# A change to a kernel

A Trainium2 kernel in Tile. Each change is traced through the code before it is run; then its result is given, and at the end why.

## The inputs

From the reference program:

~~~python
D_MODEL = 4096
BATCH = 1
SEQ = 256
DEPTH = 1
D_MIX = D_MODEL
RWKV_W = D_MIX // 2
CONV_W = D_MIX - RWKV_W
HEAD_SIZE = 64
N_HEADS = RWKV_W // HEAD_SIZE
LORA_W = 96
LORA_A = 96
CONV_K = 31
NORM_EPS = 1e-6
LN_EPS = 1e-5
GN_EPS = 1e-5 * HEAD_SIZE
SHIFT_COLS = 3 * RWKV_W + LORA_W + LORA_A
IN_COLS = SHIFT_COLS + RWKV_W + 2 * CONV_W + CONV_W
kernel_name = "hybrid_rwkv7_conformer_parallel"
_first_inputs = setup_inputs
_narrow_inputs = setup_inputs
~~~

The reference program's inputs, by name, type and shape:

~~~text
x: float32 [1, 256, 4096]
norm_pre_g: float32 [4096]
w_in: float32 [4096, 14528]
mu_shift: float32 [6336]
w0: float32 [2048]
w_lora_up: float32 [96, 2048]
a0: float32 [2048]
a_lora_up: float32 [96, 2048]
k_k: float32 [2048]
k_a: float32 [2048]
r_k: float32 [32, 64]
lnx_g: float32 [2048]
lnx_b: float32 [2048]
conv_w: float32 [31, 2048]
conv_b: float32 [2048]
cln_g: float32 [2048]
cln_b: float32 [2048]
w_pw2: float32 [2048, 2048]
b_pw2: float32 [2048]
w_out: float32 [4096, 4096]
norm_post_g: float32 [4096]
~~~

## The kernel

This version passes the check below. Parts that the changes do not touch are left out, as marked.

~~~python
from contextlib import ExitStack
import numpy as np
import concourse.bass as bass
import concourse.tile as tile
from concourse import mybir
from concourse._compat import with_exitstack
F32 = mybir.dt.float32
F32R = mybir.dt.float32r
AF = mybir.ActivationFunctionType
ALU = mybir.AluOpType
AX = mybir.AxisListType
PSUM = bass.MemoryType.PSUM
DRAM = bass.MemoryType.DRAM
P = 128
T = 256
D = 4096
W = 2048
NK = D // P
LORA = 96
CK = 31
CH = 32
NCH = T // CH
BN = 512
KC = 2
COL = dict(r=0, k=2048, v=4096, low=6144, g=6336, gv=8384, gg=10432, gc=12480)
PT = 2
RL0 = (BN + 2 * LORA) // 2
WARM = 8
SLACK = 0.0
CREDIT = 1500.0
HI_LEAD, LO_LEAD = 4, 3
APART = 4
X_EVERY = 8
MANUAL = {mybir.EngineType.PE, mybir.EngineType.DVE, mybir.EngineType.Activation}
DECAY = float(np.exp(-0.5))
PV = {}
_o = 0
for _n, _w in (("mu", 48), ("w0", 16), ("a0", 16), ("k_k", 16), ("k_a", 16),
               ("r_k", 16), ("lnx_g", 16), ("lnx_b", 16), ("conv_b", 16), ("cln_g", 16),
               ("cln_b", 16), ("conv_w", 16 * CK)):
    PV[_n] = (_o, _o + _w)
    _o += _w
PV_N = _o
CS = {}
_o = 0
for _n, _w in (("ident", 128), ("mask", 128), ("mean", 128), ("rst", NCH * (CH + 1)),
               ("bones", 128), ("eye", 16 * CH)):
    CS[_n] = (_o, _o + _w)
    _o += _w
CS_N = _o
def constants():
    c = np.zeros((P, CS_N), np.float32)
    p = np.arange(P)
    a, b = CS["ident"]
    c[:, a:b] = np.eye(P)
    a, b = CS["mask"]
    s = (p % CH)[:, None]
    j = np.arange(CH)[None, :]
    c[:, a:b] = np.concatenate([j >= s, j > s, j > s, j >= s], axis=1)
    a, b = CS["bones"]
    c[:, a:b] = (p[:, None] // 64) == (p[None, :] // 64)
    a, b = CS["mean"]
    c[:, a:b] = 1.0 / W
    a, b = CS["rst"]
    c[:, a:b] = (np.arange(NCH * (CH + 1)) % (CH + 1) != 0)[None, :]
    a, b = CS["eye"]
    l = np.arange(16)[None, :, None] % 8
    k = np.arange(CH)[None, None, :]
    c[:, a:b] = (k == 4 * l + (p // 32)[:, None, None]).reshape(P, 16 * CH)
    return c
class Meter:
    def __init__(self, eng, cost):
        self.eng = eng
        self.cost = cost
        self.ns = 0.0
    def __getattr__(self, name):
        f = getattr(self.eng, name)
        def g(*args, **kw):
            self.ns += self.cost(name, args, kw)
            return f(*args, **kw)
        return g
def _free(ap):
    n = 1
    for d in ap.shape[1:]:
        n *= d
    return n
def dve_cost(name, args, kw):
    n = _free(kw["in_"] if "in_" in kw else (kw["out"] if "out" in kw else args[0]))
    if name == "reciprocal":
        return 6.3 * n + 70
    if name in ("memset", "tensor_copy"):
        return 0.53 * n + 70
    if name == "scalar_tensor_tensor":
        return 1.04 * n + 130
    return 1.04 * n + 70
_table = [None]
def act_cost(name, args, kw):
    t = kw["func"]
    ns = 0.0
    if t not in (AF.Copy, AF.Identity, AF.Square) and t != _table[0]:
        _table[0] = t
        ns = 1290.0
    ap = sum(not isinstance(kw.get(k, 1.0), float) for k in ("scale", "bias"))
    return 0.84 * _free(kw["out"]) + 90 + 93 * ap + ns
def pe_cost(name, args, kw):
    n = _free(args[0])
    if name == "transpose":
        return 55.0
    if args[1].dtype == F32R:
        return 0.417 * n + 3.0
    return max(1.69 * n, 80.0) if args[1].shape[0] == P else 45.0
class Side:
    def __init__(self, meters, turn):
        self.turn = turn
        self.lanes = {}
        self.meters = meters
        self.base = [-1e9] * len(meters)
    def add(self, lane, gen):
        self.lanes.setdefault(lane, []).append(gen)
    def one(self, lane):
        q = self.lanes.get(lane)
        while q:
            r = next(q[0], "end")
            if r == "end":
                q.pop(0)
                continue
            return r
        return "wait"
    def step(self):
        self.turn()
        pe = self.meters[-1].ns
        for i, m in enumerate(self.meters[:-1]):
            self.base[i] = max(self.base[i], pe - m.ns - CREDIT)
        room = lambda: all(m.ns + b < pe + SLACK for m, b in zip(self.meters[:-1], self.base))
        lanes = sorted(self.lanes)
        while lanes and room():
            lanes = [l for l in lanes if room() and self.one(l) == 0]
    def drain(self, cond):
        while cond():
            self.turn()
            if all([self.one(l) == "wait" for l in sorted(self.lanes)]):
                assert not cond()
    def busy(self):
        return any(self.lanes.values())
@with_exitstack
def hybrid(ctx: ExitStack, tc, a, out):
# ... lines 147 to 149 left out
    vec = Meter(nc.vector, dve_cost)
    pe = Meter(nc.tensor, pe_cost)
    one = ctx.enter_context(tc.tile_pool(name="one", bufs=1))
    wp = ctx.enter_context(tc.tile_pool(name="wp", bufs=3))
    xp = ctx.enter_context(tc.tile_pool(name="xp", bufs=1))
    cvp = ctx.enter_context(tc.tile_pool(name="cvp", bufs=1))
    ptp = ctx.enter_context(tc.tile_pool(name="ptp", bufs=2))
    dr = ctx.enter_context(tc.tile_pool(name="dr", bufs=1, space=DRAM))
    ps_acc = ctx.enter_context(tc.tile_pool(name="ps_acc", bufs=4, space=PSUM))
    ps_tp = ctx.enter_context(tc.tile_pool(name="ps_tp", bufs=2, space=PSUM))
    ps_ch = ctx.enter_context(tc.tile_pool(name="ps_ch", bufs=1, space=PSUM))
    c_dr = dr.tile([4, P, 2, 512], F32, name="c_dr")
    y_dr = dr.tile([8, P, 512], F32, name="y_dr")
    sgc_dr = dr.tile([4, P, 1024], F32, name="sgc_dr")
    rec_dr = dr.tile([2, NCH, P, 4, 4, P], F32, name="rec_dr")
    bv_dr = dr.tile([8, P, 512], F32, name="bv_dr")
    n_dr = dr.tile([8, 4, 8, CH, CH], F32, name="n_dr")
    x_dr = dr.tile([8, 4, 8, CH, CH], F32, name="x_dr")
    cst = one.tile([P, CS["bones"][0]], F32, name="cst")
    pv = one.tile([P, PV_N], F32, name="pv")
    mlow = one.tile([LORA, 2], F32, name="mlow")
    def cs(n):
        return cst[:, CS[n][0]:CS[n][1]]
    def par(n, i):
        return pv[:, PV[n][0] + i:PV[n][0] + i + 1]
    omu = one.tile([P, 48], F32, name="omu")
    oka = one.tile([P, 16], F32, name="oka")
    omlow = one.tile([LORA, 2], F32, name="omlow")
    eps = one.tile([P, 3], F32, name="eps")
    rstd = one.tile([P, 2], F32, name="rstd")
    ss2 = one.tile([P, 2, D // BN], F32, name="ss2")
    lowh = one.tile([LORA, 2, T], F32R, name="lowh")
    lowl = one.tile([LORA, 2, T], F32R, name="lowl")
    bones = one.tile([P, P], F32R, name="bones")
    csum = one.tile([P, T], F32, name="csum")
    ident = cs("ident")
    def load_params():
        nc.sync.dma_start(out=cst, in_=a["cst"][:, 0:CS["bones"][0]])
        rw["bones"] = rw["pool"].tile([P, P], F32, name="c_sq", bufs=1)
        nc.sync.dma_start(out=rw["bones"], in_=a["cst"][:, CS["bones"][0]:CS["bones"][1]])
        nc.sync.dma_start(out=pv, in_=a["pv"])
        nc.sync.dma_start(out=mlow, in_=a["mlow"])
    def derive_params():
        hi_of(bones, rw["bones"])
        mu0, mu1 = PV["mu"]
        vec.tensor_scalar(out=omu, in0=pv[:, mu0:mu1], scalar1=-1.0, scalar2=1.0, op0=ALU.mult, op1=ALU.add)
        k0, k1 = PV["k_a"]
        vec.tensor_scalar(out=oka, in0=pv[:, k0:k1], scalar1=-1.0, scalar2=1.0, op0=ALU.mult, op1=ALU.add)
        vec.tensor_scalar(out=omlow, in0=mlow, scalar1=-1.0, scalar2=1.0, op0=ALU.mult, op1=ALU.add)
    def turn():
        tpn[0] -= tpf[0]
        tpf[0] = 0
    side = Side((vec, sca, pe), turn)
    st = {}
    rw = {}
# ... lines 205 to 207 left out
    def tp_get(shape):
        tpn[0] += 1
        return ps_tp.tile(shape, F32, name="tp")
    def tp_put():
        tpf[0] += 1
    ptn = [0]
    def pt_get(shape):
        ptn[0] += 1
        return ptp.tile(shape, F32, name="pt")
    def pt_put():
        ptn[0] -= 1
    def pt_wait():
        while ptn[0] >= PT:
            yield "wait"
    def tp_wait():
        while tpn[0] >= 2:
            yield "wait"
    def hi_of(hi, src):
        act(out=hi, in_=src, func=AF.Copy)
    def lo_of(lo, src, hi):
        vec.tensor_tensor(out=lo, in0=src, in1=hi.bitcast(F32), op=ALU.subtract)
    xT_v = a["xT"].rearrange("(kt p) t -> p kt t", p=P)
    xk_v = a["x"].rearrange("(tt p) d -> p tt d", p=P)
    XTAG = ["c_ar", "c_q", "c_bkt", "c_uv"]
    def x_load(i):
        if i < 4:
            st["xc"] = rw["pool"].tile([P, 4, T + 1], F32, name=XTAG[i], bufs=1)
        elif i % 2 == 0:
            st["xc"] = rw["pool"].tile([P, 8, T + 1], F32, name="c_st", bufs=2)
        o = 4 * (i % 2) if i > 3 else 0
        t = st["xc"][:, o:o + 4, :]
        if i == 0:
            for k in range(KC):
                (nc.sync if k else nc.scalar).dma_start(out=t[:, k, :], in_=xT_v[:, k, :])
                load(0, k)
            for k in range(KC):
                load(1, k)
            nc.sync.dma_start(out=t[:, KC:4, :], in_=xT_v[:, KC:4, :])
        else:
            nc.sync.dma_start(out=t, in_=xT_v[:, 4 * i:4 * i + 4, :])
        st["xr", i] = t
    def x_hi(kt):
        act(out=st["lh"][:, kt, :], in_=st["xr", kt // 4][:, kt % 4, 0:T], func=AF.Identity, scale=st["xr", kt // 4][:, kt % 4, T:T + 1])
    def x_lo(kt):
        vec.scalar_tensor_tensor(out=st["ll"][:, kt, :], in0=st["xr", kt // 4][:, kt % 4, 0:T], scalar=st["xr", kt // 4][:, kt % 4, T:T + 1],
                                 in1=st["lh"][:, kt, :].bitcast(F32), op0=ALU.mult, op1=ALU.subtract)
    def x_rows(i):
        t = rw["pool"].tile([P, D // 4], F32, name=("c_y", "t_bk")[i % 2], bufs=1)
        nc.sync.dma_start(out=t, in_=xk_v[:, i // 4, (i % 4) * (D // 4):(i % 4 + 1) * (D // 4)])
        st["xs", i] = t
    def x_sq(i):
        t = st["xs", i]
        act(out=t, in_=t, func=AF.Square, accum_out=ss2[:, i // 4, i % 4:i % 4 + 1])
    def job_rstd():
        s1 = one.tile([P, 2], F32, name="s1")
        vec.tensor_reduce(out=s1, in_=ss2[:, :, 0:4], axis=AX.X, op=ALU.add)
        yield
        act(out=s1, in_=s1, func=AF.Sqrt, scale=1.0 / D, bias=eps[:, 0:1])
        yield
        vec.reciprocal(out=rstd, in_=s1)
        st["rstd"] = True
        yield
    def job_low(pl):
        lowT = rw["pool"].tile([LORA, 2, T], F32, name="t_0", bufs=1)
        yield from tp_wait()
        tp = tp_get([P, 2, T])
        for i in range(2):
            for tt in range(2):
                pe.transpose(tp[0:LORA, i, tt * P:(tt + 1) * P], pl[:, tt, i * LORA:(i + 1) * LORA], ident)
        yield
        for i in range(2):
            act(out=lowT[:, i, :], in_=tp[0:LORA, i, :], func=AF.Identity, scale=omlow[:, i:i + 1])
        yield
        for i in range(2):
# ... lines 282 to 291 left out
        yield
        rw["low"] = True
    MUO = dict(r=0, k=16, v=32)
    def transposes(tp, src, half):
        for q in range(2):
            for tt in range(2):
                c0 = (half * 2 + q) * P
                pe.transpose(tp[:, q, tt * P:(tt + 1) * P], src[:, tt, c0:c0 + P], ident)
    def job_shift(kind, g, pt):
        rp = rw["pool"]
        for half in range(2):
            u = 2 * g + half
            while u >= 2 and not rw.get(("prepd", u - 2)):
                yield "wait"
            dst = rp.tile([P, 2 * T], F32, name="s_" + kind, bufs=2)
# ... lines 307 to 312 left out
            for q in range(2):
                act(out=dv[:, q, :], in_=tp[:, q, :], func=AF.Identity, scale=omu[:, m + q:m + q + 1])
            yield
            for q in range(2):
                vec.scalar_tensor_tensor(out=dv[:, q, 1:], in0=tp[:, q, 0:T - 1], scalar=par("mu", m + q),
                                         in1=dv[:, q, 1:], op0=ALU.mult, op1=ALU.add)
            tp_put()
# ... lines 320 to 323 left out
    HS = [slice(0, 64), slice(64, 128)]
    BS = [slice(0, 32), slice(64, 96)]
    KS = [slice(32, 64), slice(96, 128)]
    VR = (BS, KS)
    UR = (KS, BS)
    DIAG = ((0, 0), (1, 1), (1, 0), (0, 1))
    C1 = CH + 1
    def e2(x):
        return x.rearrange("p (g e) t -> p g e t", e=2)
    def c3(x):
        return x[:, 0:512].rearrange("p (c t) -> p c t", t=CH)
    def hold(t):
        vec.memset(t, 0.0)
    def crossed(out, in_):
        nc.gpsimd.dma_start(out=out[HS[0]], in_=in_[HS[0]])
        for q in range(2):
            nc.gpsimd.dma_start(out=out[HS[1], q * T:(q + 1) * T], in_=in_[HS[1], (1 - q) * T:(2 - q) * T])
    def head_sums(src, tag):
        rp = rw["pool"]
        hi = rp.tile([P, 512], F32R, name="t_1", bufs=1)
        hi_of(hi, src)
        yield
        lo = rp.tile([P, 512], F32R, name=tag, bufs=1)
# ... lines 347 to 350 left out
        sums = tp_get([P, 512])
        pe.matmul(sums, bones, hi, start=True, stop=False)
        pe.matmul(sums, bones, lo, start=False, stop=True)
        yield
        return sums
    def job_prep(u):
        rp = rw["pool"]
        lw = rp.tile([LORA, 2, T], F32, name="t_bk", bufs=1)
# ... lines 359 to 364 left out
        lwh = rp.tile([LORA, 2, T], F32R, name="t_0", bufs=1)
        lwl = rp.tile([LORA, 2, T], F32R, name="t_1", bufs=1)
# ... lines 367 to 370 left out
        sw = rp.tile([P, 16, C1], F32, name="t_sw", bufs=1)
        vec.memset(sw[:, :, 0:1], 0.0)
        av = rp.tile([P, 512], F32, name="t_a", bufs=1)
        for i in range(2):
            yield from tp_wait()
            z = tp_get([P, 2, T])
            for q in range(2):
                qc = slice(q * P, (q + 1) * P)
                pe.matmul(z[:, q, :], lwh[:, i, qc], lowh[:, i, :], start=True, stop=False)
                pe.matmul(z[:, q, :], lwh[:, i, qc], lowl[:, i, :], start=False, stop=False)
                pe.matmul(z[:, q, :], lwl[:, i, qc], lowh[:, i, :], start=False, stop=True)
            yield
            for q in range(2):
                if i == 0:
                    act(out=sw[:, q * 8:(q + 1) * 8, 1:C1], in_=z[:, q, :].rearrange("p (c t) -> p c t", t=CH),
                        func=AF.Sigmoid, bias=par("w0", u * 2 + q))
                else:
                    act(out=av[:, q * T:(q + 1) * T], in_=z[:, q, :], func=AF.Sigmoid, bias=par("a0", u * 2 + q))
            tp_put()
        yield
        pi_ = rp.tile([P, 16, C1], F32, name="t_pi", bufs=1)
        for q in range(2):
            vec.tensor_tensor_scan(out=pi_[:, q * 8:(q + 1) * 8, :].rearrange("p c t -> p (c t)"),
                                   data0=cs("rst"),
                                   data1=sw[:, q * 8:(q + 1) * 8, :].rearrange("p c t -> p (c t)"),
                                   initial=0.0, op0=ALU.mult, op1=ALU.add)
            yield 0
        while not all((k, u) in rw for k in "krv"):
            yield "wait"
        ks, rs, vs = (rw[(k, u)] for k in "krv")
        ksv = ks.rearrange("p (q t) -> p q t", q=2)
        rsv = rs.rearrange("p (q t) -> p q t", q=2)
        t0 = rp.tile([P, 512], F32, name="t_0", bufs=1)
        t0v = t0.rearrange("p (q t) -> p q t", q=2)
        for q in range(2):
            act(out=t0v[:, q, :], in_=ksv[:, q, :], func=AF.Square, scale=par("k_k", u * 2 + q))
        yield
        pt_ = rp.tile([P, 16, C1], F32, name="t_sw", bufs=1)
        act(out=pt_, in_=pi_, func=AF.Exp, scale=-DECAY)
        yield
        act(out=pi_, in_=pi_, func=AF.Exp, scale=DECAY)
        sp = yield from head_sums(t0, "t_bk")
        t1 = rp.tile([P, 512], F32, name="t_1", bufs=1)
        act(out=t1, in_=sp, func=AF.Sqrt)
        tp_put()
        yield
        vec.tensor_scalar(out=t1, in0=t1, scalar1=1e-12, scalar2=None, op0=ALU.max)
        for q in range(4):
            vec.reciprocal(out=t1[:, q * P:(q + 1) * P], in_=t1[:, q * P:(q + 1) * P])
            yield 0
        kkn = rp.tile([P, 512], F32, name="t_0", bufs=1)
        for q in range(2):
            vec.scalar_tensor_tensor(out=kkn[:, q * T:(q + 1) * T], in0=ksv[:, q, :], scalar=par("k_k", u * 2 + q),
                                     in1=t1[:, q * T:(q + 1) * T], op0=ALU.mult, op1=ALU.mult)
            yield 0
        qd, un = u // 4, u % 4
        if un == 0:
            rw["quad", qd] = dict(pc=rp.tile([P, 4, 16], F32, name="c_pc", bufs=2))
        pc = rw["quad", qd]["pc"][:, un]
        ar = rp.tile([P, 16, 64], F32, name="c_ar", bufs=1)
        qs = rp.tile([P, 2, NCH, 64], F32, name="c_q", bufs=1)
        bkt = rp.tile([P, NCH, 2, 64], F32, name="c_bkt", bufs=1)
        uv = rp.tile([P, NCH, 2, 64], F32, name="c_uv", bufs=1)
        bk = rp.tile([P, NCH, 2, 64], F32, name="t_bk", bufs=1)
        ar4 = ar.rearrange("p (g e) (x t) -> p g (e x) t", e=2, x=2)
        bk8 = bk.rearrange("p (g e) q (x t) -> p g (e q x) t", e=2, x=2)
        vec.tensor_tensor(out=ar4[:, :, 1:3], in0=e2(c3(kkn)), in1=e2(pt_[:, :, 0:CH]), op=ALU.mult)
        yield 0
        kh = rp.tile([P, 512], F32, name="t_1", bufs=1)
        for q in range(2):
            act(out=kh[:, q * T:(q + 1) * T], in_=av[:, q * T:(q + 1) * T], func=AF.Identity,
                scale=par("k_a", u * 2 + q), bias=oka[:, u * 2 + q:u * 2 + q + 1])
        vec.tensor_tensor(out=ar4[:, :, 0::3], in0=e2(c3(rs)), in1=e2(pt_[:, :, 1:C1]), op=ALU.mult)
        yield 0
        for q in range(2):
            nc.gpsimd.dma_start(out=rec_dr[qd, :, :, un, 0, q * 64:q * 64 + 64].rearrange("c p x -> p c x"), in_=ar[:, q * 8:q * 8 + 8, :])
        vec.tensor_tensor(out=kkn, in0=kkn, in1=av, op=ALU.mult)
        yield 0
        for q in range(2):
            qc = slice(q * 8, q * 8 + 8)
            vec.tensor_tensor(out=bk8[:, :, 2 * q + 1:2 * q + 5:3], in0=e2(c3(kkn)[:, qc]), in1=e2(pi_[:, qc, 1:C1]), op=ALU.mult)
        yield
        vec.tensor_tensor(out=kh, in0=kh, in1=ks, op=ALU.mult)
        yield 0
        for q in range(2):
            qc = slice(q * 8, q * 8 + 8)
            vec.tensor_tensor(out=bk8[:, :, 2 * q:2 * q + 6:5], in0=e2(c3(kh)[:, qc]), in1=e2(pi_[:, qc, 1:C1]), op=ALU.mult)
        yield 0
        vec.tensor_copy(out=pc, in_=pt_[:, :, CH])
        yield
        bq = rp.tile([P, 512], F32, name="t_0", bufs=1)
        while tpn[0] > 0:
            yield "wait"
        qp = [tp_get([P, NCH, 64]) for _ in range(2)]
        for c in range(NCH):
            for q, h in DIAG:
                pe.matmul(qp[h][HS[q], c, :], bk[HS[h], c, q, :], ar[HS[h], q * 8 + c, :], start=True, stop=True)
        for q in range(2):
            vec.scalar_tensor_tensor(out=bq[:, q * T:(q + 1) * T], in0=rsv[:, q, :], scalar=par("r_k", u * 2 + q),
                                     in1=kh[:, q * T:(q + 1) * T], op0=ALU.mult, op1=ALU.mult)
        yield
        for h in range(2):
            vec.tensor_tensor(out=e2(qs[:, h]), in0=e2(qp[h]),
                              in1=cs("mask").rearrange("p (e j) -> p e j", e=2).unsqueeze(1).broadcast_to([P, 4, 2, 64]), op=ALU.mult)
            tp_put()
            yield 0
        for y in range(4):
            x = y % 2
            nc.gpsimd.dma_start(out=n_dr[u, y].rearrange("(h g) k j -> k h g j", h=2),
                                in_=qs[y * CH:(y + 1) * CH, :, 1 - x::2, x * CH:(x + 1) * CH])
        rw[("n", u)] = True
        for h in range(2):
            nc.gpsimd.dma_start(out=rec_dr[qd, :, :, un, 1, h * 64:h * 64 + 64].rearrange("c p x -> p c x"), in_=qs[:, h])
        bp = yield from head_sums(bq, "t_sw")
        bv = rp.tile([P, 512], F32, name="c_bv", bufs=1)
        vec.tensor_tensor(out=bv, in0=bp, in1=vs[:, 0:512], op=ALU.mult)
        crossed(bv_dr[u], bv)
        tp_put()
        yield
        for b in range(2):
            yield from tp_wait()
            t = tp_get([P, 4, P])
            for i in range(4):
                pe.transpose(t[:, i, :], bk[:, 4 * b + i].rearrange("p q x -> p (q x)"), ident)
            yield
            act(out=bkt[:, 4 * b:4 * b + 4], in_=t.rearrange("p c (h x) -> p c h x", h=2), func=AF.Copy)
            tp_put()
        for q in range(2):
            act(out=bk[:, 0:4, q, :].rearrange("p g (e t) -> p g e t", e=2), in_=e2(c3(vs)[:, q * 8:q * 8 + 8]), func=AF.Copy)
        yield
        yield from tp_wait()
        t = tp_get([P, 4, P])
        for i in range(4):
            pe.transpose(t[:, i, :], bk[:, i].rearrange("p q x -> p (q x)"), ident)
        yield
        for e in range(2):
            act(out=uv[:, e::2], in_=t.rearrange("p c (h x) -> p c h x", h=2), func=AF.Copy)
        tp_put()
        for i, t in ((2, bkt), (3, uv)):
            nc.gpsimd.dma_start(out=rec_dr[qd, :, :, un, i].rearrange("c p x -> p c x"), in_=t.rearrange("p c h x -> p c (h x)"))
        rw[("prepd", u)] = True
        yield
    def job_inv(pr):
        rp = rw["pool"]
        while ("n", 2 * pr + 1) not in rw or (pr > 1 and not rw.get(("done", pr // 2 - 1))):
            yield "wait"
        xi = rp.tile([P, 2, 8, CH], F32, name="t_x", bufs=1)
# ... lines 518 to 521 left out
        nt = rp.tile([P, 2, CH, CH], F32, name="c_y", bufs=1)
# ... lines 523 to 529 left out
        for k in range(CH - 1):
            l, m = k // 4 + 1, CH - 1 - k
            tm = rp.tile([P, 2, 8, CH], F32, name="c_sq", bufs=1)
            vec.tensor_tensor(out=tm[:, :, 0:l, 0:m], in0=xi[:, :, 0:l, k:k + 1].broadcast_to([P, 2, l, m]),
                              in1=nt[:, :, k:k + 1, k + 1:].broadcast_to([P, 2, l, m]), op=ALU.mult)
            yield 0
            vec.tensor_tensor(out=xi[:, :, 0:l, k + 1:], in0=xi[:, :, 0:l, k + 1:], in1=tm[:, :, 0:l, 0:m], op=ALU.subtract)
# ... lines 537 to 543 left out
        if pr % 2 == 0:
            quad["x"] = rp.tile([P, 4, 8, CH], F32, name="c_x", bufs=1)
        xt = quad["x"][:, pr % 2 * 2:pr % 2 * 2 + 2]
        for y in range(4):
            for un in range(2):
                for h in range(2):
                    nc.gpsimd.dma_start(out=xt[y * CH:(y + 1) * CH, un, h * 4:h * 4 + 4],
                                        in_=x_dr[2 * pr + un, y ^ (2 * h), h * 4:h * 4 + 4].rearrange("g i j -> i g j"))
        for _ in range(15):
# ... lines 553 to 555 left out
    def job_chain(qd):
# ... lines 557 to 559 left out
        d = rw.pop(("quad", qd))
        pc, xt = d["pc"], d["xt"]
        ys = rp.tile([P, 4, 4, 2, 64], F32, name="c_y", bufs=1)
        S = pz = ry = None
        RX, RD = slice(0, 64), slice(64, 128)
        UN = range(4)
        recs = {}
        def fetch(c, half):
            if c < NCH:
                if half == 0:
                    recs[c] = rp.tile([P, 4, 4, 2, 64], F32, name="c_st", bufs=2)
                un = slice(2 * half, 2 * half + 2)
                hold(recs[c][:, 2 * half, 0, 0, 0:1])
                nc.gpsimd.dma_start(out=recs[c][:, un].rearrange("p n i h x -> p (n i h x)"), in_=rec_dr[qd, c, :, un].rearrange("p n i x -> p (n i x)"))
        def swap(x):
            return x.rearrange("p b n x -> p n b x")
        def outputs(c):
            for rows in (slice(0, P),) if c % 2 == 0 else KS:
                vec.tensor_tensor(out=ys[rows, c // 2], in0=swap(pz[rows, :, :, RX]), in1=ry[rows], op=ALU.add)
        for _ in range(8):
            yield
        for half in range(2):
            fetch(0, half)
            yield
            yield
        for _ in range(5):
            yield
        for c in range(NCH):
            vr, ur = VR[c % 2], UR[c % 2]
            ar, qs, bkt, uv = (recs[c][:, :, i] for i in range(4))
            if c > 0:
                outputs(c - 1)
                Sn = rp.tile([P, 4, 2, 64], F32, name="c_s", bufs=2)
                dec = pc[:, :, c - 1::8].unsqueeze(3).broadcast_to([P, 4, 2, 64])
                if S is None:
                    vec.tensor_tensor(out=Sn, in0=swap(pz[:, :, :, RD]), in1=dec, op=ALU.mult)
                else:
                    vec.tensor_tensor(out=Sn, in0=swap(pz[:, :, :, RD]), in1=S, op=ALU.add)
                    vec.tensor_tensor(out=Sn, in0=Sn, in1=dec, op=ALU.mult)
                S = Sn
                yield
                fetch(c + 1, 0)
                yield
                fetch(c + 1, 1)
            else:
                fetch(1, 0)
            pz = ps_ch.tile([P, 2, 4, P], F32, name="pz")
            for n in UN:
                for q, h in DIAG:
                    pe.matmul(pz[HS[q ^ h], h, n, RX], qs[vr[q], n, h, :], uv[vr[q], n, h, :], start=n == 0, stop=S is None and n == 3)
            for n in UN if S is not None else ():
                for q, h in DIAG:
                    pe.matmul(pz[HS[q ^ h], h, n, RX], ar[HS[h], n, q, :], S[HS[h], n, q, :], start=False, stop=n == 3)
            if c == 0:
                fetch(1, 1)
            yield
            ry = rp.tile([P, 4, 2, 64], F32, name="t_x", bufs=1)
            act(out=ry, in_=swap(pz[:, :, :, RX]), func=AF.Copy)
            yield
            for n in UN:
                for q, h in DIAG:
                    pe.matmul(pz[ur[q], h, n, RX], xt[ur[q ^ h], n, h * 4 + c // 2, :], ry[ur[q ^ h], n, h, :], start=True, stop=True)
            yield
            act(out=uv[ur[0]], in_=swap(pz[ur[0], :, :, RX]), func=AF.Copy, scale=-1.0)
            vec.tensor_scalar(out=uv[ur[1]], in0=swap(pz[ur[1], :, :, RX]), scalar1=-1.0, scalar2=None, op0=ALU.mult)
            yield
            for n in UN if c < NCH - 1 else ():
                for q, h in DIAG:
                    pe.matmul(pz[HS[h], q, n, RD], bkt[HS[q], n, h, :], uv[HS[q], n, h, :], start=True, stop=True)
            for n in UN:
                for q, h in DIAG:
                    ro, k0 = (KS, CH) if c % 2 else (HS, 0)
                    pe.matmul(pz[ro[q ^ h], h, n, RX], qs[ur[q], n, h, k0:], uv[ur[q], n, h, :], start=True, stop=True)
            yield
        outputs(NCH - 1)
        bvs = rp.tile([P, 4, 512], F32, name="c_st", bufs=2)
        for n in UN:
            nc.gpsimd.dma_start(out=bvs[:, n], in_=bv_dr[4 * qd + n])
        yield 0
        mv = rp.tile([P, 2, 32], F32, name="c_mv", bufs=1)
        mn, vr = mv[:, 0], mv[:, 1]
        y3 = ys.rearrange("p c n h x -> p (c n h) x")
        for b in range(4):
            sl = slice(b * 8, b * 8 + 8)
            vec.tensor_reduce(out=mn[:, sl], in_=y3[:, sl, :], axis=AX.X, op=ALU.add)
            yield 0
        vec.tensor_scalar(out=mn, in0=mn, scalar1=1.0 / 64, scalar2=None, op0=ALU.mult)
        for b in range(4):
            sl = slice(b * 8, b * 8 + 8)
            yb = y3[:, sl, :]
            vec.tensor_tensor(out=yb, in0=yb, in1=mn[:, sl].unsqueeze(2).broadcast_to([P, 8, 64]), op=ALU.subtract)
            yield
            yield
            sq = rp.tile([P, 8, 64], F32, name="c_sq", bufs=1)
            act(out=sq, in_=yb, func=AF.Square)
            yield
            vec.tensor_reduce(out=vr[:, sl], in_=sq, axis=AX.X, op=ALU.add)
            yield 0
        yield
        act(out=vr, in_=vr, func=AF.Sqrt, scale=1.0 / 64, bias=eps[:, 2:3])
        yield
        yield
        vec.reciprocal(out=vr, in_=vr)
        for b in range(4):
            sl = slice(b * 8, b * 8 + 8)
            yb = y3[:, sl, :]
            vec.tensor_tensor(out=yb, in0=yb, in1=vr[:, sl].unsqueeze(2).broadcast_to([P, 8, 64]), op=ALU.mult)
            yield 0
        yield
        for n in UN:
            u = 4 * qd + n
            yo = bvs[:, n].rearrange("p (c t) -> p c t", t=CH)
            yield from tp_wait()
            t = tp_get([P, 4, P])
            for i in range(4):
                pe.transpose(t[:, i, :], ys[:, i, n].rearrange("p h x -> p (h x)"), ident)
            yield
            for q in range(2):
                sl = slice(q * 8, q * 8 + 8)
                vec.scalar_tensor_tensor(out=yo[:, sl, :].rearrange("p (g e) t -> p g (e t)", e=2), in0=t[:, :, q * 64:q * 64 + 64],
                                         scalar=par("lnx_g", u * 2 + q), in1=yo[:, sl, :].rearrange("p (g e) t -> p g (e t)", e=2),
                                         op0=ALU.mult, op1=ALU.add)
            tp_put()
            crossed(y_dr[u], bvs[:, n])
        rw[("done", qd)] = True
        yield
    def job_conv(j, u):
        for half in range(2):
# ... lines 688 to 694 left out
            for q in range(2):
                up = cvp.tile([P, CK - 1 + T], F32, name="up", bufs=3)
                vec.memset(up[:, 0:CK - 1], 0.0)
                act(out=up[:, CK - 1:], in_=tp[:, q, :], func=AF.Copy)
                ups.append(up)
            tp_put()
            yield
            c0 = j * 4 + half * 2
            c = cvp.tile([P, 2, T], F32, name="cw", bufs=2)
            for q in range(2):
                ct = c0 + q
                vec.tensor_scalar(out=c[:, q, :], in0=ups[q][:, 0:T], scalar1=par("conv_w", ct * CK), scalar2=par("conv_b", ct),
                                  op0=ALU.mult, op1=ALU.add)
            yield 0
            for k in range(1, CK):
                for q in range(2):
                    ct = c0 + q
                    vec.scalar_tensor_tensor(out=c[:, q, :], in0=ups[q][:, k:k + T], scalar=par("conv_w", ct * CK + k),
                                             in1=c[:, q, :], op0=ALU.mult, op1=ALU.add)
                    yield 0
            if c0 == 0:
                vec.tensor_tensor(out=csum, in0=c[:, 0, :], in1=c[:, 1, :], op=ALU.add)
            else:
                for q in range(2):
                    vec.tensor_tensor(out=csum, in0=csum, in1=c[:, q, :], op=ALU.add)
            nc.gpsimd.dma_start(out=c_dr[j, :, half], in_=c.rearrange("p q t -> p (q t)"))
    def job_ln():
        yield from open_conv()
        cp = cv["pool"]
        c = cp.tile([P, 16, T], F32, name="c_c")
# ... lines 725 to 729 left out
        m = tp_get([P, T])
        pe.matmul(m, cs("mean"), csum, start=True, stop=True)
        yield
        for b in range(4):
            sl = c[:, 4 * b:4 * b + 4, :]
            vec.tensor_tensor(out=sl, in0=sl, in1=m.unsqueeze(1).broadcast_to([P, 4, T]), op=ALU.subtract)
            yield 0
        tp_put()
        yield
        s4 = cp.tile([P, 4, T], F32, name="ln_t", bufs=2)
        act(out=s4, in_=c[:, 0:4, :], func=AF.Square)
        for b in range(1, 4):
            sq = cp.tile([P, 4, T], F32, name="ln_q", bufs=1)
# ... lines 743 to 745 left out
            yield
        cv["sq"] = True
        vec.tensor_tensor(out=s4[:, 0:2, :], in0=s4[:, 0:2, :], in1=s4[:, 2:4, :], op=ALU.add)
        vec.tensor_tensor(out=csum, in0=s4[:, 0, :], in1=s4[:, 1, :], op=ALU.add)
# ... lines 750 to 752 left out
        m = tp_get([P, T])
        pe.matmul(m, cs("mean"), csum, start=True, stop=True)
        yield
        r = cp.tile([P, T], F32, name="ln_r", bufs=1)
# ... lines 757 to 763 left out
        chl = cp.tile([P, 2, 16, T], F32R, name="chl", bufs=1)
        st["ch"] = chl
        for b in range(4):
            sl = c[:, 4 * b:4 * b + 4, :]
            vec.tensor_tensor(out=sl, in0=sl, in1=r.unsqueeze(1).broadcast_to([P, 4, T]), op=ALU.mult)
            yield
            yield
            for i in range(4):
                ct = 4 * b + i
                act(out=c[:, ct, :], in_=c[:, ct, :], func=AF.Silu, scale=par("cln_g", ct), bias=par("cln_b", ct))
                yield
            hi_of(chl[:, 0, 4 * b:4 * b + 4, :], sl)
            yield
            yield
            lo_of(chl[:, 1, 4 * b:4 * b + 4, :], sl, chl[:, 0, 4 * b:4 * b + 4, :])
            cv["chk"] = 4 * b + 4
            yield
    def job_gate(j, sg):
        yield from open_conv()
        cp = cv["pool"]
        if j == 0:
            cv["m"] = cp.tile([P, 16, T], F32, name="c_m")
# ... lines 786 to 789 left out
        yl = cp.tile([P, 2, 2, T], F32, name="ln_q", bufs=1)
# ... lines 791 to 794 left out
        for half in range(2):
# ... lines 796 to 801 left out
            for q in range(2):
                ct = j * 4 + half * 2 + q
                vec.scalar_tensor_tensor(out=m[:, ct, :], in0=yl[:, half, q, :], scalar=par("lnx_b", ct), in1=tp[:, q, :],
                                         op0=ALU.add, op1=ALU.mult)
            tp_put()
            yield
    def job_mixr():
        st["mh"] = xp.tile([P, NK, T], F32R, name="lh")
        st["ml"] = xp.tile([P, NK, T], F32R, name="ll")
        for b in range(8):
            sl = slice(2 * b, 2 * b + 2)
            hi_of(st["mh"][:, sl, :], cv["m"][:, sl, :])
            yield
            lo_of(st["ml"][:, sl, :], cv["m"][:, sl, :], st["mh"][:, sl, :])
            cv["mix"].update((2 * b, 2 * b + 1))
            yield
# ... lines 818 to 847 left out
    def ev_r0(acc):
        yield from pt_wait()
        st["r0"] = pt_get([P, 2, BN])
        for tt in range(2):
            act(out=st["r0"][:, tt, 0:RL0], in_=acc[tt], func=AF.Copy, scale=rstd[:, tt:tt + 1])
            yield
    def ev_low(acc):
        yield from pt_wait()
        pl = pt_get([P, 2, 2 * LORA])
        for tt in range(2):
            act(out=st["r0"][:, tt, RL0:BN], in_=acc[tt][:, 0:BN - RL0], func=AF.Copy, scale=rstd[:, tt:tt + 1])
            act(out=pl[:, tt, :], in_=acc[tt][:, BN - RL0:RL0], func=AF.Copy, scale=rstd[:, tt:tt + 1])
            yield
        side.add("1", job_shift("r", 0, st["r0"]))
        side.add("1", job_low(pl))
    def ev_gc(j):
        def f(acc):
            yield from pt_wait()
            sg = pt_get([P, 2, BN])
            for tt in range(2):
                act(out=sg[:, tt, :], in_=acc[tt], func=AF.Silu, scale=rstd[:, tt:tt + 1])
                yield
            nc.gpsimd.dma_start(out=sgc_dr[j], in_=sg.rearrange("p a b -> p (a b)"))
            pt_put()
        return f
    def open_conv():
        while not rw.get(("done", 1)):
            yield "wait"
        if "pool" not in cv:
            for _ in range(5):
                yield
        if "pool" not in cv:
            rw["ctx"].close()
            cv["pool"] = ctx.enter_context(tc.tile_pool(name="cp", bufs=1))
    def ev_gg(j):
        def f(acc):
            yield from pt_wait()
            sg = pt_get([P, 2, BN])
            for tt in range(2):
                act(out=sg[:, tt, :], in_=acc[tt], func=AF.Sigmoid, scale=rstd[:, tt:tt + 1])
                yield
            cv["sg"] = sg
        return f
    def ev_gv(j):
        def f(acc):
            sg = cv["sg"]
            for tt in range(2):
                vec.scalar_tensor_tensor(out=sg[:, tt, :], in0=acc[tt], scalar=rstd[:, tt:tt + 1], in1=sg[:, tt, :],
                                         op0=ALU.mult, op1=ALU.mult)
                yield
            side.add("5", job_conv(j, sg))
            if j == 3:
                side.add("5", job_ln())
        return f
    def ev_g(j):
        def f(acc):
            yield from pt_wait()
            sg = pt_get([P, 2, BN])
            for tt in range(2):
                act(out=sg[:, tt, :], in_=acc[tt], func=AF.Silu, scale=rstd[:, tt:tt + 1])
                yield
            side.add("2", job_gate(j, sg))
            if j == 3:
                side.add("2", job_mixr())
        return f
    def pre_pw(j):
        cp = cv["pool"]
        sg = cp.tile([P, 2, BN], F32, name="ln_t", bufs=2)
        nc.gpsimd.dma_start(out=sg.rearrange("p a b -> p (a b)"), in_=sgc_dr[j])
        bb = cp.tile([P, BN], F32, name="bb", bufs=2)
        nc.gpsimd.dma_start(out=bb, in_=a["b_pw2"][0:1, j * BN:(j + 1) * BN].broadcast_to([P, BN]))
        cv["pw", j] = (sg, bb)
    def ev_pw(j):
        def f(acc):
            sg, bb = cv["pw", j]
            yield from pt_wait()
            yc = pt_get([P, 2, BN])
            for tt in range(2):
                vec.tensor_tensor(out=yc[:, tt, :], in0=acc[tt], in1=bb, op=ALU.add)
                vec.tensor_tensor(out=yc[:, tt, :], in0=yc[:, tt, :], in1=sg[:, tt, :], op=ALU.mult)
                yield
            side.add("2", job_mixc(j, yc))
        return f
    NB = D // BN
    def pre_out(j):
        cp = cv["pool"]
        gb = cp.tile([P, BN], F32, name="bb", bufs=2)
        nc.gpsimd.dma_start(out=gb, in_=a["norm_post_g"][0:1, j * BN:(j + 1) * BN].broadcast_to([P, BN]))
        cv["go", j] = gb
    def out_tile(j, acc, tt, mid=None):
        gb = cv["go", j]
        junk = tp_get([P, BN])
        act(out=junk, in_=acc[tt], func=AF.Square, accum_out=ss2[:, tt, j:j + 1])
        tp_put()
        if mid:
            mid()
        vec.tensor_tensor(out=cv["o"][:, tt, j * BN:(j + 1) * BN], in0=acc[tt], in1=gb, op=ALU.mult)
    def ev_out(j):
        def f(acc):
            if j == 0:
                cv["o"] = cv["pool"].tile([P, 2, D], F32, name="chl", bufs=1)
            if j == NB - 2:
                cv["xr"] = []
                for q in range(2):
                    t = cv["pool"].tile([P, D], F32, name="c_c" if q else "c_m")
# ... lines 953 to 961 left out
    def finish(tt, acc):
        s2 = one.tile([P, 1], F32, name="s2")
        r2 = one.tile([P, 1], F32, name="r2")
        def root():
            vec.tensor_reduce(out=s2, in_=ss2[:, tt], axis=AX.X, op=ALU.add)
            act(out=s2, in_=s2, func=AF.Sqrt, scale=1.0 / D, bias=eps[:, 0:1])
        out_tile(NB - 1, acc, tt, root)
        vec.reciprocal(out=r2, in_=s2)
# ... lines 970 to 976 left out
    blocks = []
    def add(w, cols, nk, lhs, ev, pre=None):
        blocks.append(dict(w=w, cols=cols, n=sum(n for _, n in cols), nk=nk, lhs=lhs, ev=ev, pre=pre))
    X = lambda: (st["lh"], st["ll"])
    CHL = lambda: (st["ch"][:, 0], st["ch"][:, 1])
    MX = lambda: (st["mh"], st["ml"])
# ... lines 983 to 1004 left out
    for bi, k0 in head + [(bi, k0) for bi, b in enumerate(blocks[2:], 2) for k0 in range(0, b["nk"], KC)]:
# ... lines 1006 to 1008 left out
    st["lh"] = xp.tile([P, NK, T], F32R, name="lh")
    st["ll"] = xp.tile([P, NK, T], F32R, name="ll")
    st["warm"] = one.tile([P, 1], F32, name="warm")
    rw["ctx"] = ExitStack()
    rw["pool"] = rw["ctx"].enter_context(tc.tile_pool(name="rp", bufs=1))
    raws, his, los = {}, {}, {}
    def load(i, kk=None):
        if i >= len(chunks):
            return
        bi, k0 = chunks[i]
        b = blocks[bi]
        t = raws[i] if kk else wp.tile([P, KC, b["n"]], F32, name="wr", bufs=4)
# ... lines 1021 to 1029 left out
    def w_hi(s):
# ... lines 1031 to 1035 left out
        if bi == len(blocks) - 1 and k in KEEP:
            pool, tag, n = KEEP[k]
            t = (cv["pool"] if pool else ptp).tile([P, 2, BN], F32R, name=tag, bufs=n)
            his[s], los[s] = t[:, 0], t[:, 1]
        else:
            his[s] = wp.tile([P, blocks[bi]["n"]], F32R, name="wh", bufs=5)
        hi_of(his[s], raws[i][:, kk, :])
    def w_lo(s):
        if s >= len(slots):
            return
        bi, k, i, kk = slots[s]
        if bi == 0:
            x_lo(k)
        if s not in los:
            los[s] = wp.tile([P, blocks[bi]["n"]], F32R, name="wl", bufs=5)
        lo_of(los[s], raws[i][:, kk, :], his[s])
    def mm(acc, tt, b, k, hi, lo, start, stop):
        lh, ll = b["lhs"]()
        ts = slice(tt * P, (tt + 1) * P)
        pe.matmul(acc[tt], lh[:, k, ts], hi, start=start, stop=False)
        pe.matmul(acc[tt], lh[:, k, ts], lo, start=False, stop=False)
        pe.matmul(acc[tt], ll[:, k, ts], hi, start=False, stop=stop)
    HOLD = 22
    KEEP = {22: (1, "ln_t", 2), 23: (1, "ln_t", 2), 24: (1, "ln_q", 1), 25: (0, "pt", 2), 26: (0, "pt", 2)}
    held = []
    HL, LL, RL = HI_LEAD, LO_LEAD, 5
    with tc.manual_schedule(engines=MANUAL):
        x_load(0)
        warm = ptp.tile([P, 512], mybir.dt.bfloat16, name="pt")
# ... lines 1065 to 1069 left out
        junk = ps_tp.tile([P, 512], F32, name="tp")
# ... lines 1071 to 1082 left out
        for s, (bi, k, i, kk) in enumerate(slots):
# ... lines 1084 to 1097 left out
            if k == 0:
                if b["pre"]:
                    b["pre"]()
                b["acc"] = [ps_acc.tile([P, b["n"]], F32, name="acc") for _ in range(2)]
# ... lines 1102 to 1136 left out
def kernel(**inputs):
# ... lines 1138 to 1142 left out
    for n, v in arrays.items():
        aps[n] = nc.dram_tensor("in_" + n, v.shape, mybir.dt.from_np(v.dtype), kind="ExternalInput").ap()
    out = nc.dram_tensor("out_0", (T, D), F32, kind="ExternalOutput").ap()
# ... lines 1146 to 1151 left out
    def cols(v):
        return v.reshape(-1, P).T
# ... lines 1154 to 1166 left out
~~~

## The check

Each version is built for the chip and then run in the instruction-level simulator with its race detector on. The run must end, and the outputs must be finite and agree with the reference within bounds. A version can fail by a data race, a semaphore race, a deadlock, NaN or inf, wrong values, a read of memory that it has not written, or a refusal by the build. The simulator fills memory that was never written with NaN and refuses most reads of bytes that still belong to an earlier tile. Tile gives a tile its slot at its first write; tiles of one tag take their slots in the order in which the code first writes them, while other ready work may be reordered; a deadlock over slots is found when the kernel is built.

## Change 1, to the kernel above

~~~diff
--- before.py
+++ after.py
@@ -56,7 +56,7 @@
     a, b = CS["mask"]
     s = (p % CH)[:, None]
     j = np.arange(CH)[None, :]
-    c[:, a:b] = np.concatenate([j >= s, j > s, j > s, j >= s], axis=1)
+    c[:, a:b] = np.concatenate([j >= s, j > s, j >= s, j > s], axis=1)
     a, b = CS["bones"]
     c[:, a:b] = (p[:, None] // 64) == (p[None, :] // 64)
     a, b = CS["mean"]
@@ -327,7 +327,10 @@
     VR = (BS, KS)
     UR = (KS, BS)
     DIAG = ((0, 0), (1, 1), (1, 0), (0, 1))
+    BKX = [[slice(2 * q, 2 * q + 6, 5) for q in range(2)], [slice(2 * q + 1, 2 * q + 5, 3) for q in range(2)]]
     C1 = CH + 1
+    def side_of(u):
+        return u // 2 % 2
     def e2(x):
         return x.rearrange("p (g e) t -> p g e t", e=2)
     def c3(x):
@@ -434,13 +437,15 @@
         bk = rp.tile([P, NCH, 2, 64], F32, name="t_bk", bufs=1)
         ar4 = ar.rearrange("p (g e) (x t) -> p g (e x) t", e=2, x=2)
         bk8 = bk.rearrange("p (g e) q (x t) -> p g (e q x) t", e=2, x=2)
-        vec.tensor_tensor(out=ar4[:, :, 1:3], in0=e2(c3(kkn)), in1=e2(pt_[:, :, 0:CH]), op=ALU.mult)
+        sd = side_of(u)
+        inner, outer = slice(1, 3), slice(0, 4, 3)
+        vec.tensor_tensor(out=ar4[:, :, outer if sd else inner], in0=e2(c3(kkn)), in1=e2(pt_[:, :, 0:CH]), op=ALU.mult)
         yield 0
         kh = rp.tile([P, 512], F32, name="t_1", bufs=1)
         for q in range(2):
             act(out=kh[:, q * T:(q + 1) * T], in_=av[:, q * T:(q + 1) * T], func=AF.Identity,
                 scale=par("k_a", u * 2 + q), bias=oka[:, u * 2 + q:u * 2 + q + 1])
-        vec.tensor_tensor(out=ar4[:, :, 0::3], in0=e2(c3(rs)), in1=e2(pt_[:, :, 1:C1]), op=ALU.mult)
+        vec.tensor_tensor(out=ar4[:, :, inner if sd else outer], in0=e2(c3(rs)), in1=e2(pt_[:, :, 1:C1]), op=ALU.mult)
         yield 0
         for q in range(2):
             nc.gpsimd.dma_start(out=rec_dr[qd, :, :, un, 0, q * 64:q * 64 + 64].rearrange("c p x -> p c x"), in_=ar[:, q * 8:q * 8 + 8, :])
@@ -448,13 +453,13 @@
         yield 0
         for q in range(2):
             qc = slice(q * 8, q * 8 + 8)
-            vec.tensor_tensor(out=bk8[:, :, 2 * q + 1:2 * q + 5:3], in0=e2(c3(kkn)[:, qc]), in1=e2(pi_[:, qc, 1:C1]), op=ALU.mult)
+            vec.tensor_tensor(out=bk8[:, :, BKX[1 - sd][q]], in0=e2(c3(kkn)[:, qc]), in1=e2(pi_[:, qc, 1:C1]), op=ALU.mult)
         yield
         vec.tensor_tensor(out=kh, in0=kh, in1=ks, op=ALU.mult)
         yield 0
         for q in range(2):
             qc = slice(q * 8, q * 8 + 8)
-            vec.tensor_tensor(out=bk8[:, :, 2 * q:2 * q + 6:5], in0=e2(c3(kh)[:, qc]), in1=e2(pi_[:, qc, 1:C1]), op=ALU.mult)
+            vec.tensor_tensor(out=bk8[:, :, BKX[sd][q]], in0=e2(c3(kh)[:, qc]), in1=e2(pi_[:, qc, 1:C1]), op=ALU.mult)
         yield 0
         vec.tensor_copy(out=pc, in_=pt_[:, :, CH])
         yield
@@ -470,14 +475,15 @@
                                      in1=kh[:, q * T:(q + 1) * T], op0=ALU.mult, op1=ALU.mult)
         yield
         for h in range(2):
-            vec.tensor_tensor(out=e2(qs[:, h]), in0=e2(qp[h]),
-                              in1=cs("mask").rearrange("p (e j) -> p e j", e=2).unsqueeze(1).broadcast_to([P, 4, 2, 64]), op=ALU.mult)
+            for e in range(2):
+                vec.tensor_tensor(out=qs[:, h, e::2], in0=qp[h][:, e::2],
+                                  in1=cs("mask")[:, CH * (e ^ sd):CH * (e ^ sd) + 64].unsqueeze(1).broadcast_to([P, 4, 64]), op=ALU.mult)
             tp_put()
             yield 0
         for y in range(4):
             x = y % 2
             nc.gpsimd.dma_start(out=n_dr[u, y].rearrange("(h g) k j -> k h g j", h=2),
-                                in_=qs[y * CH:(y + 1) * CH, :, 1 - x::2, x * CH:(x + 1) * CH])
+                                in_=qs[y * CH:(y + 1) * CH, :, (1 - x) ^ sd::2, x * CH:(x + 1) * CH])
         rw[("n", u)] = True
         for h in range(2):
             nc.gpsimd.dma_start(out=rec_dr[qd, :, :, un, 1, h * 64:h * 64 + 64].rearrange("c p x -> p c x"), in_=qs[:, h])
@@ -496,7 +502,12 @@
             act(out=bkt[:, 4 * b:4 * b + 4], in_=t.rearrange("p c (h x) -> p c h x", h=2), func=AF.Copy)
             tp_put()
         for q in range(2):
-            act(out=bk[:, 0:4, q, :].rearrange("p g (e t) -> p g e t", e=2), in_=e2(c3(vs)[:, q * 8:q * 8 + 8]), func=AF.Copy)
+            vq = c3(vs)[:, q * 8:q * 8 + 8]
+            if sd == 0:
+                act(out=bk[:, 0:4, q, :].rearrange("p g (e t) -> p g e t", e=2), in_=e2(vq), func=AF.Copy)
+            else:
+                for e in range(2):
+                    act(out=bk[:, 0:4, q, CH * (1 - e):CH * (2 - e)], in_=vq[:, e::2], func=AF.Copy)
         yield
         yield from tp_wait()
         t = tp_get([P, 4, P])
@@ -563,6 +574,8 @@
         S = pz = ry = None
         RX, RD = slice(0, 64), slice(64, 128)
         UN = range(4)
+        SIDES = ((0, slice(0, 2)), (1, slice(2, 4)))
+        PAIRS = (0, 2, 1, 3)
         recs = {}
         def fetch(c, half):
             if c < NCH:
@@ -574,8 +587,12 @@
         def swap(x):
             return x.rearrange("p b n x -> p n b x")
         def outputs(c):
-            for rows in (slice(0, P),) if c % 2 == 0 else KS:
-                vec.tensor_tensor(out=ys[rows, c // 2], in0=swap(pz[rows, :, :, RX]), in1=ry[rows], op=ALU.add)
+            if c % 2 == 0:
+                vec.tensor_tensor(out=ys[:, c // 2], in0=swap(pz[:, :, :, RX]), in1=ry, op=ALU.add)
+            else:
+                for sd, nn in SIDES:
+                    for rows in VR[1 - sd]:
+                        vec.tensor_tensor(out=ys[rows, c // 2, nn], in0=swap(pz[rows, :, nn, RX]), in1=ry[rows, nn], op=ALU.add)
         for _ in range(8):
             yield
         for half in range(2):
@@ -585,7 +602,7 @@
         for _ in range(5):
             yield
         for c in range(NCH):
-            vr, ur = VR[c % 2], UR[c % 2]
+            vrs, urs = ([R[(c + n // 2) % 2] for n in UN] for R in (VR, UR))
             ar, qs, bkt, uv = (recs[c][:, :, i] for i in range(4))
             if c > 0:
                 outputs(c - 1)
@@ -606,7 +623,7 @@
             pz = ps_ch.tile([P, 2, 4, P], F32, name="pz")
             for n in UN:
                 for q, h in DIAG:
-                    pe.matmul(pz[HS[q ^ h], h, n, RX], qs[vr[q], n, h, :], uv[vr[q], n, h, :], start=n == 0, stop=S is None and n == 3)
+                    pe.matmul(pz[HS[q ^ h], h, n, RX], qs[vrs[n][q], n, h, :], uv[vrs[n][q], n, h, :], start=n == 0, stop=S is None and n == 3)
             for n in UN if S is not None else ():
                 for q, h in DIAG:
                     pe.matmul(pz[HS[q ^ h], h, n, RX], ar[HS[h], n, q, :], S[HS[h], n, q, :], start=False, stop=n == 3)
@@ -616,20 +633,23 @@
             ry = rp.tile([P, 4, 2, 64], F32, name="t_x", bufs=1)
             act(out=ry, in_=swap(pz[:, :, :, RX]), func=AF.Copy)
             yield
-            for n in UN:
+            for n in PAIRS:
+                ur = urs[n]
                 for q, h in DIAG:
                     pe.matmul(pz[ur[q], h, n, RX], xt[ur[q ^ h], n, h * 4 + c // 2, :], ry[ur[q ^ h], n, h, :], start=True, stop=True)
             yield
-            act(out=uv[ur[0]], in_=swap(pz[ur[0], :, :, RX]), func=AF.Copy, scale=-1.0)
-            vec.tensor_scalar(out=uv[ur[1]], in0=swap(pz[ur[1], :, :, RX]), scalar1=-1.0, scalar2=None, op0=ALU.mult)
+            for sd, nn in SIDES:
+                ur = urs[2 * sd]
+                act(out=uv[ur[0], nn], in_=swap(pz[ur[0], :, nn, RX]), func=AF.Copy, scale=-1.0)
+                vec.tensor_scalar(out=uv[ur[1], nn], in0=swap(pz[ur[1], :, nn, RX]), scalar1=-1.0, scalar2=None, op0=ALU.mult)
             yield
             for n in UN if c < NCH - 1 else ():
                 for q, h in DIAG:
                     pe.matmul(pz[HS[h], q, n, RD], bkt[HS[q], n, h, :], uv[HS[q], n, h, :], start=True, stop=True)
-            for n in UN:
+            for n in PAIRS:
+                ur, ro, k0 = urs[n], vrs[n], CH * ((c + n // 2) % 2)
                 for q, h in DIAG:
-                    ro, k0 = (KS, CH) if c % 2 else (HS, 0)
-                    pe.matmul(pz[ro[q ^ h], h, n, RX], qs[ur[q], n, h, k0:], uv[ur[q], n, h, :], start=True, stop=True)
+                    pe.matmul(pz[ro[q ^ h], h, n, RX], qs[ur[q], n, h, k0:k0 + CH], uv[ur[q], n, h, :], start=True, stop=True)
             yield
         outputs(NCH - 1)
         bvs = rp.tile([P, 4, 512], F32, name="c_st", bufs=2)
@@ -675,10 +695,13 @@
                 pe.transpose(t[:, i, :], ys[:, i, n].rearrange("p h x -> p (h x)"), ident)
             yield
             for q in range(2):
-                sl = slice(q * 8, q * 8 + 8)
-                vec.scalar_tensor_tensor(out=yo[:, sl, :].rearrange("p (g e) t -> p g (e t)", e=2), in0=t[:, :, q * 64:q * 64 + 64],
-                                         scalar=par("lnx_g", u * 2 + q), in1=yo[:, sl, :].rearrange("p (g e) t -> p g (e t)", e=2),
-                                         op0=ALU.mult, op1=ALU.add)
+                yq = yo[:, q * 8:q * 8 + 8, :]
+                if side_of(u) == 0:
+                    yq = [(yq.rearrange("p (g e) t -> p g (e t)", e=2), t[:, :, q * 64:q * 64 + 64])]
+                else:
+                    yq = [(yq[:, e::2], t[:, :, q * 64 + CH * (1 - e):q * 64 + CH * (2 - e)]) for e in range(2)]
+                for o, i in yq:
+                    vec.scalar_tensor_tensor(out=o, in0=i, scalar=par("lnx_g", u * 2 + q), in1=o, op0=ALU.mult, op1=ALU.add)
             tp_put()
             crossed(y_dr[u], bvs[:, n])
         rw[("done", qd)] = True
~~~

### Trace

1. Hunks in order.
- `mask`: block order becomes [j>=s, j>s, j>=s, j>s], 32 columns each.
- `BKX`, `side_of(u) = u // 2 % 2`: units 0,1,4,5 are side 0, units 2,3,6,7 side 1.
- `ar4` writes: kkn and r swap `inner`/`outer` on side 1.
- `bk8` writes through `BKX[1 - sd]`, `BKX[sd]`.
- Masking of `qp[h]` (PSUM "tp") into `qs`, split by chunk parity e.
- `n_dr` DMA: chunk parity `(1 - x) ^ sd`.
- v copy into `bk[:, 0:4]`: halves swapped on side 1.
- `SIDES`, `PAIRS`; `outputs` split by side on odd chunks.
- `vrs`, `urs` per unit; first matmul group uses `vrs[n]`.
- X matmuls in `PAIRS` order, rows `urs[n]`; `uv` copies out of `pz` per side.
- Last matmuls: 32 rows `vrs[n]`, 32 columns from `k0`.
- Final `lnx_g` step: halves unswapped on side 1.

2. Layout, with p = (c + sd) % 2. `ar4` index is (e x). Side 0: kkn in `1:3` gives (e0,x1), (e1,x0); r in 0,3. Side 1: kkn in 0,3, r in 1,2. So p=0 holds [r, a], p=1 holds [a, r].
`bk8` index is e·4+q·2+x. `BKX[0][q]` = 2q, 2q+5 gives (e0,x0), (e1,x1); `BKX[1][q]` = 2q+1, 2q+4 gives (e0,x1), (e1,x0). Side 0 puts kh in `BKX[0]`, kkn in `BKX[1]`, as before; side 1 swaps them. So p=0 holds [k, b], p=1 holds [b, k]. All 8 indices are written on both sides.

3. Mask. Is the window right for each p? It starts at `CH * (e ^ sd)`. p=0: columns 0:64 = [j>=s, j>s] for [r, a]. p=1: columns 32:96 = [j>s, j>=s] for [a, r]. On side 0 these equal the old 0:64 and 64:128. `mask` has no other printed reader. One PSUM input and one SBUF input per instruction, shapes [128,4,64]: legal.

4. `n_dr`. The b-row, a-column block lies at rows 32:64, columns 32:64 for p=0 and rows 0:32, columns 0:32 for p=1. y=0: x=0 needs p=1; side 0 takes parity 1, side 1 takes 1^1=0, p=1. y=1: x=1 needs p=0; side 1 takes parity 1, p=0. `xt` rows y then hold the inverse of the chunk whose `UR[p]` covers y: p=0 gives `KS` (y odd), p=1 gives `BS` (y even). The index `h * 4 + c // 2` is unchanged. The middle of `job_inv` is left out.

5. v copy. Side 1 writes chunk parity e to columns `CH * (1 - e)`; after the transpose even chunks lie in rows 32:64, 96:128 = `KS`. c=0, n=2: `vrs` = `VR[1]` = `KS`; c=1: `VR[0]` = `BS`, where odd chunks landed. `n // 2` equals `side_of(4*qd+n)` = (2qd + n//2) % 2. The k rows of `qs` match: p=1 has k at x=1, rows `KS`.

6. First group in `pz` ([128,2,4,128] fp32, 4 KiB, bank = index h). Do the written-bits survive? `start=n == 0` still fires for the four `DIAG` entries: (0,0) bank 0 rows 0:64, (1,1) bank 1 rows 0:64, (1,0) bank 0 rows 64:128, (0,1) bank 1 rows 64:128. The Trainium skill, "PSUM — Partial Sum Buffer", states that such a start clears the bits of the whole bank on the quadrants written; n=1..3 then overwrite, whatever their input rows, and the `S` matmuls accumulate.

7. Row tiles on one bank × quadrant. The same page states that two TensorE writes from different row tiles of one tiling mode into one bank × quadrant collide. Old first group: bank 0 rows 0:64 always came from `vr[0]` for a given chunk. New, c=0: n=0,1 read rows 0:32 (`BS[0]`), n=2,3 read rows 32:64 (`KS[0]`), both K=32, both writing `pz[0:64, 0, n, RX]`. Order: n1(0,0), n1(1,1), n1(1,0), n1(0,1), n2(0,0). The three between use row tiles 64, 64, 0. Both writes go to the one tile `pz`, and Tile gives two TensorE instructions queue order only, which does not cover row tiles. The Trainium skill, "TensorE: Matmul & The Clock Gate", states that matmuls start and end in program order but overlap across tiles by a few ns offset. n1(0,1) shares row tile 0 with n1(0,0), and n2(0,0) starts after it; whether that keeps n1(0,0) finished, the Trainium skill does not say. The closer pair is n1(0,1), rows 0:32, bank 1 rows 64:128, and n2(0,1), rows 32:64, same region; between them lie row tiles 32, 96, 96. No printed line places a wait in either pair. The old code has 32-row then 64-row writes to these regions, a change of tiling mode, which settles nothing here. This is an unordered same-bank × quadrant pair that the change creates in every chunk, c=0 to 7.

8. X matmuls. c=0, n=0 (`KS`): outputs bank 0 q1 from row 32, bank 1 q3 from row 32, bank 0 q3 from row 96, bank 1 q1 from row 96. n=2 (`BS`): quadrants 0 and 2 from rows 0 and 64. Each bank × quadrant has one row tile. Columns of the other side keep the first group's data.

9. `uv` copies. ScalarE reads `ur[0]`, VectorE `ur[1]`: quadrants {1,0} against {3,2}, disjoint. Each writes u into the `urs` rows of its own units, leaving the v rows.

10. RD matmuls write columns 64:128; their starts clear bits only. Last group, c=0, n=0: `k0`=0 (r columns), input rows `KS`, output rows `BS[q^h]`; n=2: `k0`=32, input `BS`, output `KS[q^h]`. These are the rows where `ry` holds the r products. Bank 0 q0 takes row 32 only, q1 row 0 only: one row tile each.

11. `outputs`. Even c: full add; the r rows are valid, the `urs` rows hold X results plus `ry`, all written. Odd c: side 0 needs p=1, `KS` = `VR[1]`; side 1 needs p=0, `BS` = `VR[0]`; `VR[1 - sd]` gives both and overwrites the filler rows. Side 1 so holds odd chunks in `BS`; the final hunk reads parity e from `CH * (1 - e)`: e=0 at 32:64, e=1 at 0:32, as stored. The group norm works per row and is unaffected.

12. Space. No new tile; `tp_put` still runs once per h.

13. Weighing. Layout, mask, inverse and output indices agree for both sides, so wrong values and unwritten reads are not expected. The one fault found is step 7: writes to one bank × quadrant of `pz` from row tiles 0 and 32 (and 64 and 96) at the n=1 to n=2 boundary, with nothing but queue order between them. Three matmuls separate each pair, so a pass remains possible, but no printed line closes it. The forecast is a PSUM bank conflict in the first chunk of `job_chain`.

Verdict before the run: it fails with a data race (chance of passing: 42 in 100).

### Result

The version failed with a data race.

~~~text
PsumBankConflict: PSUM bank conflict (core 0): PE WRITE(pz_6906) and the earlier PE WRITE(pz_6906) both use PSUM bank 6, partitions 0-31, and nothing orders them: the earlier instruction is PE instruction #3161 and engine PE is only synchronized with PE instructions through #3126. PSUM collision: two Tensor Engine matmuls from different row tiles (stationary operands at SBUF partitions 0 and 32, tiling mode 32x64) write the same PSUM bank quadrant (partitions 0-63 and 0-63) without ordering. The PE array runs different row tiles of one tiling mode concurrently; on trn2 this is NRT error 1004 (PSUM_COLLISION) at 4 or more fp32 columns per matmul and silently wrong sums at 1-2 columns.
Prior Instruction I-6911 :  PE Matmult out=[dt.float32@pz_6906_set+128:[[1024, 64], [1, 64]]] in=[dt.float32@c_st_6737_set+896:[[2048, 32], [1, 64]], dt.float32@c_st_6737_set+640:[[2048, 32], [1, 64]]] start_tensor_calc=False stop_tensor_calc=False tile_size=(32, 64) tile_position=(0, 0) 
Current Instruction I-6915 :  PE Matmult wait:S[DMASW5_49]>=256 out=[dt.float32@pz_6906_set+256:[[1024, 64], [1, 64]]] in=[dt.float32@c_st_6737_set+66944:[[2048, 32], [1, 64]], dt.float32@c_st_6737_set+66688:[[2048, 32], [1, 64]]] start_tensor_calc=False stop_tensor_calc=False tile_size=(32, 64) tile_position=(32, 0) 
~~~

## Trying a fix

Step 7 found this. I-6911 is n=1, q=0, h=0 from row 0; I-6915 is n=2, q=0, h=0 from row 32; both write `pz` bank 6, partitions 0-63. `vrs[n]` set it off. All chunks need an order between sides; splitting the `ry` copy supplies one.

~~~diff
--- before.py
+++ after.py
@@ -622,15 +622,17 @@
                 fetch(1, 0)
             pz = ps_ch.tile([P, 2, 4, P], F32, name="pz")
-            for n in UN:
-                for q, h in DIAG:
-                    pe.matmul(pz[HS[q ^ h], h, n, RX], qs[vrs[n][q], n, h, :], uv[vrs[n][q], n, h, :], start=n == 0, stop=S is None and n == 3)
-            for n in UN if S is not None else ():
-                for q, h in DIAG:
-                    pe.matmul(pz[HS[q ^ h], h, n, RX], ar[HS[h], n, q, :], S[HS[h], n, q, :], start=False, stop=n == 3)
-            if c == 0:
-                fetch(1, 1)
-            yield
-            ry = rp.tile([P, 4, 2, 64], F32, name="t_x", bufs=1)
-            act(out=ry, in_=swap(pz[:, :, :, RX]), func=AF.Copy)
+            for sd, nn in SIDES:
+                for n in UN[nn]:
+                    for q, h in DIAG:
+                        pe.matmul(pz[HS[q ^ h], h, n, RX], qs[vrs[n][q], n, h, :], uv[vrs[n][q], n, h, :], start=n % 2 == 0, stop=S is None and n % 2 == 1)
+                for n in UN[nn] if S is not None else ():
+                    for q, h in DIAG:
+                        pe.matmul(pz[HS[q ^ h], h, n, RX], ar[HS[h], n, q, :], S[HS[h], n, q, :], start=False, stop=n % 2 == 1)
+                if sd == 0:
+                    if c == 0:
+                        fetch(1, 1)
+                    yield
+                    ry = rp.tile([P, 4, 2, 64], F32, name="t_x", bufs=1)
+                act(out=ry[:, nn], in_=swap(pz[:, :, nn, RX]), func=AF.Copy)
             yield
             for n in PAIRS:
~~~

ScalarE reads both banks of `pz` after side 0, and side 1's matmuls write those banks, so Tile makes them wait for that read. Within a side each bank and quadrant takes one 32-row tile. The new start at n=2 clears bits only after side 0's `S` sums are complete. Tiles and yields keep their counts. The risks are the disjoint-column wait and a fault in the later groups, hidden so far. Chance of passing: 84 in 100.

The patched version passed the check.

The check now accepts an order between the two sides, but the patched version was not run on a chip. The patch cures the fault: side 1's matmuls wait for ScalarE's read of side 0, in every chunk. It adds a wait between the first groups of the two sides, which in change 1 followed each other in queue order alone, and it keeps the layout change. The new `start` and `stop` terms were not tested apart from the split, so their need is not proven.

## Why change 1 failed

The rule is in the message and in the Trainium skill, "PSUM — Partial Sum Buffer": TensorE writes from different row tiles of one tiling mode into one bank × quadrant collide unless software orders them. In the original kernel all four units shared `vr[q]`, so in this group each bank × quadrant saw one row tile.

With 64 fp32 columns per matmul, a chip gives error 1004 if the writes overlap.

The trace in hindsight. The forecast was right. Step 7 decided it. One phrase there is false: "The closer pair is n1(0,1)" with n2(0,1). Both pairs are four issues apart, with three matmuls between, and the message reports the first, n1(0,0) with n2(0,0). The phrase "No printed line places a wait in either pair" is false too: I-6915 carries `wait:S[DMASW5_49]>=256`, a wait for a DMA, and `fetch(0, half)` loads units 2 and 3 by a DMA of their own. That wait leaves PE synchronized only through #3126, as the message says, and the earlier matmul is #3161, so it does not order the two writes.

The failure settles the doubt of steps 7 and 13 for the checker: three intervening matmuls do not count as ordering. The patched version keeps the layout, mask and output hunks and passes, which supports steps 2 to 5 and 11. Step 4 rested partly on the left-out middle of `job_inv`.

To carry over. When a change makes a matmul's input partition range depend on the loop index while the outputs stay in one PSUM tile, list for each bank × quadrant the row tile and tile size of every matmul that writes it; two row tiles of one tiling mode with only queue order between them can collide, and the check refuses them.
